# A change to a kernel

A Trainium2 kernel in raw Bass. Each change is traced through the code before it is run; then its result is given, and at the end why.

## The inputs

From the reference program:

~~~python
D_MODEL = 1024
BATCH = 1
SEQ = 128
DEPTH = 2
DEC_BATCH = 1
DEC_SEQ = 512
PAST_LEN = 128
GRID_W = 64
ROPE_BASE = 10000.0
EPS = 1e-6
Q_BLOCK = 128
H_M = 4
DK_M = 64
DV_M = 128
MLSTM_CHUNK = 64
F_BIAS = 3.0
H_A = 8
Q_RANK = 384
KV_RANK = 256
NOPE_A = 64
ROPE_A = 32
V_A = 64
H_D = 4
DK_D = 64
DV_D = 128
D_FF = 4 * D_MODEL
IN_SPLITS = (H_M * DK_M, H_M * DK_M, H_M * DV_M, H_M * DV_M, 4 * H_M,
             Q_RANK, KV_RANK, ROPE_A,
             H_D * 2 * DK_D, H_D * 2 * DK_D, H_D * DV_D,
             3 * D_MODEL)
IN_COLS = (2 * H_M * DK_M + 2 * H_M * DV_M + 4 * H_M + Q_RANK + KV_RANK + ROPE_A
           + 4 * H_D * DK_D + H_D * DV_D + 3 * D_MODEL)
kernel_name = "hybrid_mlstm_mla_diffattn_dit_step"
~~~

The reference program's inputs, by name, type and shape:

~~~text
x_prompt: float32 [1, 128, 1024]
x_sample: float32 [1, 512, 1024]
c: float32 [1, 1024]
cache_mla_ckv: float32 [1, 2, 128, 256]
cache_mla_krope: float32 [1, 2, 128, 32]
cache_diff_k: float32 [1, 2, 128, 4, 128]
cache_diff_v: float32 [1, 2, 128, 4, 128]
state_mlstm_C: float32 [1, 2, 2, 4, 64, 128]
state_mlstm_n: float32 [1, 2, 2, 4, 64]
state_mlstm_m: float32 [1, 2, 2, 4]
c_ctx: float32 [1024]
w_mod: float32 [2, 1024, 6144]
b_mod: float32 [2, 6144]
norm1_g: float32 [2, 1024]
w_in: float32 [2, 1024, 6832]
mlstm_gate_b: float32 [2, 16]
mlstm_norm_g: float32 [2, 512]
mla_q_norm_g: float32 [2, 384]
mla_w_q_up: float32 [2, 384, 768]
mla_kv_norm_g: float32 [2, 256]
mla_w_kv_up: float32 [2, 256, 1024]
diff_lambda: float32 [2, 4, 64]
diff_norm_g: float32 [2, 512]
w_br_mlstm: float32 [2, 512, 1024]
w_br_mla: float32 [2, 512, 1024]
w_br_diff: float32 [2, 512, 1024]
w_out: float32 [2, 1024, 1024]
norm2_g: float32 [2, 1024]
w_ff1: float32 [2, 1024, 4096]
w_ff2: float32 [2, 4096, 1024]
final_norm_g: float32 [1024]
~~~

## The kernel

This version passes the check below. Parts that the changes do not touch are left out, as marked.

~~~python
import math
from contextlib import ExitStack
import numpy as np
import concourse.bass as bass
from concourse import mybir
D = 1024
CTX, LAT, PAST = 128, 512, 128
DEPTH = 2
T = CTX + LAT
TK = T + PAST
HALF = T // 2
P = 128
KD = D // P
H_M, DK_M, DV_M = 4, 64, 128
H_A, NOPE, ROPE, V_A = 8, 64, 32, 64
Q_RANK, KV_RANK = 384, 256
KQ, KKV = Q_RANK // P, KV_RANK // P
H_D, DK_D, DV_D = 4, 64, 128
D_FF = 4 * D
EPS = 1e-6
GRID_W = 64
# ... lines 22 to 27 left out
MOD_CHUNKS = 6
# ... lines 29 to 36 left out
RAW, SPLIT = 4, 2
# ... lines 38 to 56 left out
USE_ORDER = [("norm1", 1), ("mv", 2), ("mg", 1), ("mq", 2), ("mk", 2), ("mo", 1), ("bc", 3), ("mo", 1), ("bc", 3),
             ("ms", 1), ("mo", 1), ("ms", 1), ("mo", 1), ("ms", 18), ("acq", KQ), ("mt", H_M), ("merge_m", 2),
             ("ckv", KKV), ("merge_m", 14), ("qup", 8), ("kr", 1), ("kvn", 4), ("kvv", 3), ("ma", H_A * 5),
             ("dq", 8), ("dv", 2), ("da", H_D * 10), ("merge_a", 16), ("merge_d", 16),
# ... lines 61 to 88 left out
    at, out = 0, {}
# ... lines 90 to 99 left out
PAST_C, PAST_W = _columns([("ckv", KKV * PAST), ("kr", PAST), ("dk", 4 * PAST), ("dv", H_D * DV_D)])
NEG = -1e30
def unit(n):
    g, side = divmod(n, 2)
    d, pair = g % 2, g // 2
    h = 2 * pair + side
    return g, d, h, pair, 64 * side
LATE = 4
def key_tiles(d):
    return (0, 1, 2, 3, LATE) if d == 0 else (3, 2, 1, 0, LATE)
def span(d, j):
    if j == LATE:
# ... lines 112 to 114 left out
for _d in range(2):
    _at = 0
    for _j in range(LATE + 1):
# ... lines 118 to 120 left out
def trunk(nc, xT, condT, consts, small_d, past_d, first_d, w_d, yT, o_ckv, o_kr, o_dk, o_dv, o_C, o_m):
# ... lines 122 to 124 left out
    with ctx:
        base = [(nc.sbuf_base + 63) // 64 * 64]
        def at(name, shape, offset, dt=f32):
            return nc.alloc_sbuf_tensor_at(name, shape, dt, offset=offset)
# ... lines 129 to 132 left out
        def sem(name):
            return ctx.enter_context(nc.semaphore(name))
# ... lines 135 to 146 left out
        cols = sb("cols", [P, 32])
        mod_row = sb("mod_row", [P, 2, 256])
        rs = sb("rs", [P, T])
        sq = sb("sq", [P, 2, T])
        t1, t2 = sb("t1", [P, T]), sq[:, 1, :]
        stage = sb("stage", [P, 2, T])
        A0 = base[0]
        first_mod = at("first_mod", [P, MOD_A, BLK], A0)
        qm, km = at("qm", [P, 2, T], A0), at("km", [P, 2, T], A0 + 5120)
        q_map = [stage, sq]
        vm = at("vm", [P, 5, H_M, DV_1], A0 + 10240)
        om_hi, om_lo = at("om_hi", [P, 4, T], A0, f32r), at("om_lo", [P, 4, T], A0 + 10240, f32r)
        mo_th = at("mo_th", [P, 4, T], A0 + 20672)
        ea = at("ea", [P, 4, E_W], A0 + 30912)
        rows = [at("row0", [ROWS, T], A0 + 53440), at("row1", [ROWS, T], A0 + 56000), t1[0:ROWS, :], rs[0:ROWS, :],
                at("row4", [ROWS, T], A0 + 58560), at("row5", [ROWS, T], A0 + 61120)]
        c_new = at("c_new", [P, 4, DV_1], A0 + 53440)
        acol, ecol = at("acol", [P, 5, ROWS], A0 + 63680), at("ecol", [P, 6, ROWS], A0 + 64448)
        ktok, kw = at("ktok", [P, 256], A0 + 65344), at("kw", [P, 4, P], A0 + 66368)
        more_bcd = at("more_bcd", [P, 2, T], A0 + 68416)
        bcd = [sq[:, 0, :], sq[:, 1, :], more_bcd[:, 0, :], more_bcd[:, 1, :]]
        rden, ssq = at("rden", [P, 2, 6], A0 + 73536), at("ssq", [P, H_M, 5], A0 + 73600)
        rms = at("rms", [P, H_M, 5], A0 + 73728)
        q_a, o_a = at("q_a", [96, H_A, T], A0), at("o_a", [P, 4, T], A0)
        k_a = at("k_a", [96, H_A, TK], A0 + 20480)
        qn_hi, qn_lo = at("qn_hi", [P, KQ, T], A0 + 20480, f32r), at("qn_lo", [P, KQ, T], A0 + 28160, f32r)
        acq = at("acq", [P, KQ, T], A0 + 35840)
        oa_hi, oa_lo = at("oa_hi", [P, 4, T], A0 + 50176, f32r), at("oa_lo", [P, 4, T], A0 + 60416, f32r)
        v_a, ckv = at("v_a", [P, 6, 512], A0 + 45056), at("ckv", [P, KKV, TK], A0 + 45056)
        ckv_hi, ckv_lo = at("ckv_hi", [P, KKV, TK], A0 + 57344, f32r), at("ckv_lo", [P, KKV, TK], A0 + 63488, f32r)
        prob_a = at("prob_a", [P, 2, T], A0 + 57344)
        probT_a = at("probT_a", [P, 4, 5, P], A0 + 62464)
        q_d, k_d = at("q_d", [P, 4, T], A0), at("k_d", [P, 4, TK], A0 + 10240)
# ... lines 180 to 185 stand in the diff
        two = ctx.enter_context(nc.psum_tensor("two", [P, 2, 512], f32))
        last_two = ctx.enter_context(nc.psum_tensor("last_two", [P, 2, 512], f32))
        one = [last_two[:, b, :] for b in range(2)]
        def c_(name, rows_=slice(0, P)):
            return cst[rows_, CONST[name][0]:CONST[name][1]]
        def s_(name, rows_=slice(0, P)):
# ... lines 192 to 195 left out
        masks = [c_("mask_f"), c_("mask_b")]
        def slots(n):
            return (two, last_two)[n % 2][:, :, 0:3 * (DV_M + 1)].rearrange("p b (s e) -> p b s e", e=DV_M + 1)
        def num_slot(n, i):
            return slots(n)[:, i // 3, i % 3, :]
        def tokens(i):
# ... lines 202 to 208 stand in the diff
        ready, free = [sem("ready_a"), sem("ready_b")], [sem("free_a"), sem("free_b")]
        cond_loaded = sem("cond_loaded")
        x_loaded, cst_loaded, small_loaded = sem("x_loaded"), sem("cst_loaded"), sem("small_loaded")
        early_loaded = sem("early_loaded")
        first_mod_loaded = [sem(f"first_mod_loaded{i}") for i in range(MOD_A // 4)]
        started = sem("started")
        cond_done = sem("cond_done")
        q_map_ready = sem("q_map_ready")
        gather_done, small_sum = sem("gather_done"), sem("small_sum")
        row_copied, row_turned = sem("row_copied"), sem("row_turned")
        silu_done, mod_kept = sem("silu_done"), sem("mod_kept")
        head_sum, head_sum_free = sem("head_sum"), sem("head_sum_free")
        sq_ready, sq_used = sem("sq_ready"), sem("sq_used")
        rs_ready, rs_used = sem("rs_ready"), sem("rs_used")
        whole, hi_done, lo_done = sem("whole"), sem("hi_done"), sem("lo_done")
        src_ready = sem("src_ready")
        vm_ready, qk_ready, mo_ready = sem("vm_ready"), sem("qk_ready"), sem("mo_ready")
# ... lines 226 to 239 left out
        pT_ready, pT_copied, o_ready, o_copied = sem("pT_ready"), sem("pT_copied"), sem("o_ready"), sem("o_copied")
# ... lines 241 to 249 left out
        def wait_ready(e, l, i, more=0):
            e.wait_ge(ready[i % 2], l * (USES // 2) + more + i // 2 + 1)
        def halves(t, n=HALF):
            return t[:, :, 0:n]
        def two_parts(ap, n=HALF):
            return ap.rearrange("p (a t) -> p a t", t=n)
# ... lines 256 to 262 stand in the diff
            return (0, CTX) if t == LATE else (CTX, TK)
        def queries(t):
            return (0, CTX) if t == LATE else (CTX + P * t, CTX + P * t + P)
        block = ctx.enter_context(nc.Block())
        @block.sync
        def _(sp):
# ... lines 269 to 283 left out
        def _(pool):
# ... lines 285 to 293 left out
            def weighted_queries(l, g):
                pool.wait_ge(inter_ready, l * 4 + g + 1)
                nc.gpsimd.tensor_tensor(stage[:, g % 2, 0:LAT], stage[:, g % 2, 0:LAT], qm[:, g // 2, CTX:T],
# ... lines 297 to 321 left out
        def _(pe):
# ... lines 323 to 325 left out
            def project(l, uses, first_block, tiles, nk, hi, lo, n=HALF, arrived=None):
                for p in range(tiles * nk):
                    m, k = divmod(p, nk)
                    b, q = divmod(p, 8)
                    slot, col = (first_block + b) % SPLIT, P * q
# ... lines 331 to 337 left out
                    for h in range(2):
                        ps = t[:, h, 0:n]
                        wh, wl = w_hi[:, slot, col:col + P], w_lo[:, slot, col:col + P]
# ... lines 341 to 369 left out
            def sums(l, use, first_sq, n, gathered=None, off=0):
                wait_free(pe, l, use, off)
                t, b, _ = buf(use)
                for k in range(n) if gathered is None else (0, n - 1):
                    src = sq[:, k % 2, :]
                    if gathered is not None and k == 0:
                        src = t1
# ... lines 377 to 385 left out
            def head_sums(l, name, heads):
                for h in heads:
# ... lines 388 to 391 left out
                    for a in range(2):
                        last = mm((two, last_two)[h % 2][:, a, 0:HALF], ones, sq[:, h % 2, a * HALF:(a + 1) * HALF],
                                  start=True, stop=True)
                    last.then_inc(head_sum, 1)
            def small_sums(l, t, first_sq, n):
                for k in range(n):
                    pe.wait_ge(sq_ready, l * SQUARES + first_sq + k + 1)
                    for h in range(2):
                        last = mm(t[:, h, 0:HALF], ones, sq[:, k % 2, h * HALF:(h + 1) * HALF],
# ... lines 401 to 415 left out
            def mod_turn(l, c, out):
                q = l * MOD_CHUNKS + c
                pe.wait_ge(row_copied, q + 1)
                for j in range(2):
                    last = nc.tensor.transpose(out[:, P * j:P * j + P], mod_row[:, q % 2, P * j:P * j + P], ident)
                last.then_inc(row_turned, 1)
            def mod_beside(l):
# ... lines 423 to 437 stand in the diff
                if m == 0:
                    pe.wait_ge(o_copied, (l - 1) * 16 + 8)
                if k == 0:
                    pe.wait_ge(row_copied, l * MOD_CHUNKS + q)
                mod_block(l, KD * q + k, one[0][:, 0:256])
                mod_block(l, KD * q + k + 1, one[0][:, 0:256])
                if k == 2 and q:
                    mod_turn(l, q - 1, one[1][:, 0:256])
# ... lines 446 to 457 left out
                    if pair_hook:
                        pair_hook(p)
            def attend(l, name, maps, side, unit0, set0, q_of, k_of, v_of, heads, prob, probT, beside=None):
                units = attention_units(heads, side)
                def scores(i):
                    h, t = units[i]
                    q0, q1 = queries(t)
                    k0, k1 = keys(t)
                    if maps == 2 and t == 0:
                        pe.wait_ge(q_map_ready, l * H_D + h + 1)
                    for m in range(maps):
                        use = USE[name][maps * i + m]
                        wait_free(pe, l, use)
                        ps, b, _ = buf(use)
                        n = (k1 - k0) // (1 if t == LATE else 2)
                        for c in range((k1 - k0) // n):
                            last = mm(ps[:, c, 0:n], q_of(h, m)[:, q0:q1], k_of(h, m)[:, k0 + c * n:k0 + c * n + n],
                                      start=True, stop=True)
                        last.then_inc(ready[b], 1)
                def turn(i):
                    h, t = units[i]
                    if maps == 2 and i == 0:
                        pe.wait_ge(v_copied, l * 2 + 2)
                    pe.wait_ge(p_ready, l * 60 + unit0 + i + 1)
                    if i:
                        pe.wait_ge(pT_copied, l * 60 + unit0 + i)
                    src = prob_tile(prob, maps, i, 0)
                    for c in range(1 if t == LATE else 5):
                        out = two[:, 0, P * c:P * c + P] if c < 4 else two[:, 1, 0:P]
                        last = nc.tensor.transpose(out, src[:, P * c:P * c + P], ident)
                    last.then_inc(pT_ready, 1)
                def values(j):
                    p, t = divmod(j, 5)
                    pe.wait_ge(pT_copied, l * 60 + unit0 + side * (j + 1))
                    if p and t in (0, LATE):
                        pe.wait_ge(o_copied, l * 16 + 2 * (set0 + p) - (t == 0))
                    m = P // side
                    for c in range(1 if t == LATE else 5):
                        for g in range(side):
                            turned = probT[:, (side * j + g) % (2 * side), c, :]
                            r = slice(m * g, m * g + m)
                            if t == LATE:
                                last = mm(one[1][r, 0:CTX], v_of(side * p + g, 0), turned, start=True, stop=True)
                            else:
                                last = mm(one[0][r, P * t:P * t + P], v_of(side * p + g, c + 1), turned,
# ... lines 503 to 519 stand in the diff
                    pe.wait_ge(silu_done, 1)
                    for k in range(KD):
                        mod_block(0, k, two[:, 0, 0:256])
                    sums(0, USE["norm1"][0], FIRST_SQ["norm1"], KD, 1)
                    for k in range(KD):
                        mod_block(0, KD + k, two[:, 1, 0:256])
                    mod_turn(0, 0, last_two[:, 0, 0:256])
                    mod_turn(0, 1, last_two[:, 1, 0:256])
# ... lines 528 to 555 left out
                def broadcast(i):
# ... lines 557 to 564 left out
                    for h, o, a, z in pieces:
                        for d in range(2):
                            r = slice(32 * d, 32 * d + H_M)
# ... lines 568 to 570 left out
                def m_scores(g, i):
# ... lines 572 to 578 left out
                    for side in range(2):
                        r = slice(64 * side, 64 * side + 64)
                        last = mm(t[:, side, 0:q1 - q0], km[r, pair, s0:s0 + P], qm[r, pair, q0:q1],
                                  start=True, stop=True)
                    last.then_inc(ready[b], 1)
                def m_values(n):
                    g, d, h, pair, par = unit(n)
                    r = slice(par, par + 64)
# ... lines 587 to 594 left out
                    for i in key_tiles(d)[0:4]:
# ... lines 596 to 598 left out
                        mm(out, stage[r, g % 2, P * i:P * i + P], C0[r, 2 * d + pair, 0:DV_M + 1],
# ... lines 600 to 604 left out
                    a = E_AT[d][LATE]
                    mm(num_slot(n, LATE), A[:, a:a + CTX], vm[:, 0, h, 0:DV_M + 1], start=True, stop=True)
# ... lines 607 to 677 left out
                attend(l, "ma", 1, 2, 0, 0, lambda h, m: q_a[:, h, :], lambda h, m: k_a[:, h, :],
                       lambda h, c: v_a[:, c, V_A * h:V_A * h + V_A], H_A, prob_a, probT_a, mod_beside(l))
# ... lines 680 to 682 left out
                        mod_pair(l + 1, m)
                project_tokens(l, USE["dv"], FIRST_BLOCK["dv"])
                if l + 1 < DEPTH:
                    pe.wait_ge(mod_kept, (l + 1) * MOD_CHUNKS + 1)
                    mod_turn(l + 1, 1, one[1][:, 0:256])
                    pe.wait_ge(mod_kept, (l + 1) * MOD_CHUNKS + 2)
                pe.wait_ge(roped, l * 11 + 11)
                pe.wait_ge(past_loaded, l * 64 + 64)
                attend(l, "da", 2, 1, 40, 4, lambda h, m: q_map[h % 2][:, m, :], lambda h, m: k_d[:, h, :],
                       lambda h, c: v_d[:, c, P * h:P * h + P], H_D, prob_d, probT_d)
                def behind_pair_a(p):
                    if p == 0:
                        pe.wait_ge(o_copied, l * 16 + 16)
                    head_sums(l, "dn", (p,))
                merge(l, "merge_a", oa_hi, oa_lo, "oa", None, behind_pair_a)
                merge(l, "merge_d", od_hi, od_lo, "od")
                project(l, USE["wout"], FIRST_BLOCK["wout"], 8, KD, act_hi, act_lo,
                        arrived=lambda k: l * SPLITS + FIRST_SPLIT["y"] + k + 1)
# ... lines 701 to 713 left out
        def _(act):
            f = nc.scalar.activation
            def squares(l, first_sq, tiles, sources_wait=True, only=None):
                for k, ap in enumerate(tiles):
# ... lines 718 to 723 left out
                    f(sq[:, k % 2, :], ap, ACT.Square).then_inc(sq_ready, 1)
            def inverse_root(l, use, norm, n):
# ... lines 726 to 728 left out
                f(two_parts(rs[:, :]), halves(t), ACT.Ln, bias=eps, scale=1.0 / n).then_inc(free[b], 1)
                act.drain()
                f(rs[:, :], rs[:, :], ACT.Exp, scale=-0.5).then_inc(rs_ready, 1)
            def small_root(l, t, norm, n):
                act.wait_ge(rs_used, l * N_NORMS + norm + 1)
                act.wait_ge(small_sum, l * 2 + norm - NORMS["kn"] + 1)
                f(two_parts(rs[:, :]), halves(t), ACT.Ln, bias=eps, scale=1.0 / n)
                act.drain()
                f(rs[:, :], rs[:, :], ACT.Exp, scale=-0.5).then_inc(rs_ready, 1)
            def head_square(l, name, tiles, h):
                act.wait_ge(src_ready, l * N_SOURCES + SOURCES[name] + h + 1)
                f(sq[:, h % 2, :], tiles[:, h, :], ACT.Square).then_inc(sq_ready, 1)
            def head_root(l, name, h):
                act.wait_ge(rs_used, l * N_NORMS + NORMS[name] + h + 1)
                act.wait_ge(head_sum, l * 4 + h + 1)
                f(two_parts(rs[:, :]), halves((two, last_two)[h % 2]), ACT.Ln, bias=eps, scale=1.0 / P)\
                    .then_inc(head_sum_free, 1)
                act.drain()
                f(rs[:, :], rs[:, :], ACT.Exp, scale=-0.5).then_inc(rs_ready, 1)
# ... lines 748 to 754 left out
            def gate(l, name, first_gate, m):
# ... lines 756 to 759 left out
                f(two_parts(stage[:, m % 2, :]), halves(t), ACT.Tanh, scale=0.5).then_inc(free[b], 1)
                act.drain().then_inc(gate_ready, 1)
            def merge(l, name, first_gate, start=0, behind=None):
                for m in range(start, 8):
                    gate(l, name, first_gate, m)
                    if behind:
                        behind(m)
            def attend(l, name, maps, side, unit0, set0, heads, prob, probT, exp0, beside=None):
# ... lines 768 to 779 stand in the diff
                            out, src = dst[:, 0:CTX], ps[:, 0, 0:CTX]
                        else:
                            out, src = two_parts(dst), halves(ps)
                        f(out, src, ACT.Exp, bias=neg_max[:, col:col + 1],
                          accum_out=row_sum[:, col:col + 1]).then_inc(free[b], 1)
                        act.drain().then_inc(exped, 1)
                def copyT(i):
                    h, t = units[i]
                    act.wait_ge(pT_ready, l * 60 + unit0 + i + 1)
                    if i >= 2 * side:
                        act.wait_ge(o_ready, l * 60 + unit0 + side * (i // side - 1))
                    n = CTX if t == LATE else T
# ... lines 792 to 804 stand in the diff
                act.dma_start(small[:, :], small_d[l]).then_inc(small_loaded, 16)
            def lambda_exps(l):
                act.wait_ge(lam_sums, l + 1)
                f(lam_tmp[:, 0:2], lam_tmp[:, 0:2], ACT.Exp).then_inc(lam_exps, 1)
            def keep_row(l, c, src):
                q = l * MOD_CHUNKS + c
                act.wait_ge(mod_block_used, KD * (q + 1))
                if q >= 2:
                    act.wait_ge(row_turned, q - 1)
# ... lines 814 to 820 stand in the diff
                for k in range(KD):
                    act.wait_ge(whole, l * SPLITS + FIRST_SPLIT[split_name] + k + 1)
                    for g, a, b in GROUPS:
                        last = f(act_hi[:, k, a:b], y[:, k, a:b], ACT.Identity,
                                 bias=mods[:, l, first_shift + k, g:g + 1])
                    last.then_inc(hi_done, 1)
# ... lines 827 to 834 left out
            f(t1[:, 0:32 * KD].rearrange("p (k g) -> p k g", g=32), cond[:, :, :], ACT.Tanh, scale=0.5).then_inc(cond_done, 1)
# ... lines 836 to 838 left out
            for l in range(DEPTH):
# ... lines 840 to 877 left out
                def weights_of_state(g):
# ... lines 879 to 882 left out
                    for n in (2 * g, 2 * g + 1):
                        _, d, h, _, par = unit(n)
                        r = slice(par, par + 64)
                        last = f(stage[r, g % 2, 0:LAT], bc_all[r, H_M * d + h, CTX:T], ACT.Exp,
                                 bias=s_("m0", r)[:, H_M * d + h:H_M * d + h + 1])
                    last.then_inc(inter_ready, 1)
                def exps(g):
                    d = g % 2
                    for j in key_tiles(d):
                        for n in (2 * g, 2 * g + 1):
# ... lines 893 to 896 left out
                            bias = acol[:, 0 if j == LATE else j + 1, row:row + 1]
                            a, (q0, q1), own = E_AT[d][j], span(d, j), 0 if j == LATE else CTX + P * j
# ... lines 899 to 904 left out
                def keep_values(n):
                    g, d, h, pair, par = unit(n)
                    r = slice(par, par + 64)
# ... lines 908 to 984 left out
                for m in range(8):
# ... lines 986 to 992 left out
                    else:
                        if m >= 6:
                            act.wait_ge(roped, l * 11 + 1)
                        f(two_parts(stage[:, m % 2, :]), halves(t), ACT.Copy, scale=scale).then_inc(free[b], 1)
# ... lines 997 to 1004 left out
                f(two_parts(stage[64:128, 0, :]), halves(t)[64:128], ACT.Copy).then_inc(free[b], 1)
                act.drain().then_inc(raw_kept, 1)
                act.dma_start(o_kr[l], stage[64:96, 0, 0:CTX]).then_inc(kr_stored, 16)
# ... lines 1008 to 1015 left out
                attend(l, "ma", 1, 2, 0, 0, H_A, prob_a, probT_a, 0, rows_beside(l))
                if l + 1 < DEPTH:
                    act.wait_ge(mod_kept, l * MOD_CHUNKS + MOD_CHUNKS)
# ... lines 1019 to 1021 left out
                round_tiles(l, "oa", [(oa_hi[:, k, :], o_a[:, k, :]) for k in range(4)])
                act.wait_ge(lo_done, l * SPLITS + FIRST_SPLIT["oa"] + 4)
                act.dma_start(v_d[:, 5, :], past_d[l, :, PAST_C["dv"][0]:PAST_C["dv"][1]]).then_inc(past_loaded, 16)
                act.dma_start(k_d[:, :, T:TK], past_d[l, :, PAST_C["dk"][0]:PAST_C["dk"][1]]
                              .rearrange("p (k t) -> p k t", t=PAST)).then_inc(past_loaded, 16)
                for m in range(8):
# ... lines 1028 to 1031 left out
                    f(two_parts(stage[:, m % 2, :]), halves(t), ACT.Copy, scale=DK_D ** -0.5 if m < 4 else 1.0)\
                        .then_inc(free[b], 1)
                    act.drain().then_inc(raw_kept, 1)
                    if l + 1 < DEPTH and m in (4, 7):
                        keep_row(l + 1, m // 7, one[0][:, 0:256])
                act.wait_ge(roped, l * 11 + 11)
                act.dma_start(o_dk[l], k_d[:, :, 0:CTX]).then_inc(diff_stored, 16)
# ... lines 1039 to 1045 left out
                attend(l, "da", 2, 1, 40, 4, H_D, prob_d, probT_d, 40)
                act.wait_ge(diff_stored, l * 32 + 32)
                def behind_gate_a(m):
                    if m % 2:
                        h = m // 2
                        head_square(l, "dn", q_d, h)
                        head_root(l, "dn", h)
                        head_hi(l, "od", q_d, od_hi, h)
# ... lines 1054 to 1060 left out
                def relu(c, m):
# ... lines 1062 to 1065 left out
                    f(two_parts(sq[:, m % 2, :]), halves(t), ACT.Relu).then_inc(free[b], 1)
                    act.drain().then_inc(relu_ready, 1)
                def round_ff(c, m):
                    act.wait_ge(whole, l * SPLITS + c * 8 + (FIRST_SPLIT["ff"] + m + 1))
                    f(ff_hi[:, m, :], stage[:, m % 2, :], ACT.Copy).then_inc(hi_done, 1)
# ... lines 1071 to 1081 left out
        def _(dve):
# ... lines 1083 to 1086 left out
            def gather(l, first_sq, k):
                if 0 < k < KD - 1:
                    dve.wait_ge(sq_ready, l * SQUARES + first_sq + k + 1)
                    v.tensor_tensor(t1[:, :], sq[:, 0, :] if k == 1 else t1[:, :], sq[:, k % 2, :], ALU.add)\
# ... lines 1091 to 1094 left out
            def merge(l, name, first_gate, behind=None):
                for m in range(8):
# ... lines 1097 to 1100 left out
                    dst = y[:, m, :] if first_gate == 0 else t1[:, :]
                    v.scalar_tensor_tensor(two_parts(dst), two_parts(stage[:, m % 2, :]), 1.0, halves(t), ALU.add,
                                           ALU.mult).then_inc(free[b], 1)
                    dve.drain()
                    if first_gate == 0:
                        dve.drain().then_inc(y_done, 1)
                    else:
                        v.tensor_tensor(y[:, m, :], y[:, m, :], t1[:, :], ALU.add).then_inc(y_done, 1)
                        dve.drain()
                    if first_gate == 16:
                        dve.drain().then_inc(whole, 1)
                    if behind:
                        behind(m)
            def attend(l, name, maps, side, unit0, set0, heads, prob, exp0, out, lay_out=None, beside=None):
                units = attention_units(heads, side)
                def maxes(i):
                    h, t = units[i]
                    for m in range(maps):
# ... lines 1119 to 1132 stand in the diff
                    p0 = prob_tile(prob, maps, i, 0)[:, 0:n]
                    if maps == 1:
                        v.tensor_scalar(p0, p0, row_sum[:, c0:c0 + 1], None, ALU.mult).then_inc(p_ready, 1)
                    else:
                        p1 = prob_tile(prob, maps, i, 1)[:, 0:n]
                        v.tensor_scalar(p1, p1, row_sum[:, c0 + 1:c0 + 2], neg_lam, ALU.mult, ALU.mult)
                        dve.drain()
                        v.scalar_tensor_tensor(p0, p0, row_sum[:, c0:c0 + 1], p1, ALU.mult, ALU.add)\
                            .then_inc(p_ready, 1)
                    dve.drain()
                def outputs(j):
                    p, t = divmod(j, 5)
                    if t >= LATE - 1:
                        dve.wait_ge(o_ready, l * 60 + unit0 + side * (j + 1))
# ... lines 1147 to 1153 stand in the diff
                        if maps == 2 and t == LATE and h + 2 < heads:
# ... lines 1155 to 1162 stand in the diff
            for s, n in ((free[0], 1), (free[1], 1), (rs_used, 1), (y_done, 2), (relu_used, 2)):
                v.memset(cols[:, 0:1], 0.0).then_inc(s, n)
                dve.drain()
            v.memset(cols[:, 0:1], 0.0).then_inc(started, 1)
            dve.wait_ge(cond_done, 1)
            silu = t1[:, 0:32 * KD].rearrange("p (k g) -> p k g", g=32)
# ... lines 1169 to 1171 left out
            v.memset(cols[:, 0:32], 0.0)
            dve.drain()
            def start_lambda(l):
                dve.wait_ge(small_loaded, l * 16 + 16)
                lam = s_("lam").rearrange("p (a d) -> p a d", d=DK_D)
                v.tensor_tensor(t1[:, 0:64], lam[:, 0, :], lam[:, 1, :], ALU.mult)
                v.tensor_tensor(t1[:, 64:128], lam[:, 2, :], lam[:, 3, :], ALU.mult)
                dve.drain()
                v.tensor_reduce(lam_tmp[:, 0:2], t1[:, 0:128].rearrange("p (a d) -> p a d", d=64), AX.X, ALU.add)\
# ... lines 1181 to 1188 left out
            def keep_mod(l, q, c, src):
                dve.wait_ge(row_turned, l * MOD_CHUNKS + q + 1)
# ... lines 1191 to 1193 left out
                                .to_broadcast([P, 4, 2, 2]), ALU.add)
                dve.drain()
                if c == 1:
                    keep_scale(l, scale1, 1, "n1")
                if c == 4:
                    keep_scale(l, scale2, 4, "n2")
# ... lines 1200 to 1207 stand in the diff
                v.scalar_tensor_tensor(scale[:, :, :], mods[:, l, 8 * j:8 * j + 8, :], 1.0,
                                       s_(g).unsqueeze(2).to_broadcast([P, KD, 2]), ALU.add, ALU.mult)
                dve.drain()
            def scale_x(scale, m):
                for g, a, b in GROUPS:
                    v.tensor_scalar(y[:, m, a:b], x[:, m, a:b], scale[:, m, g:g + 1], None, ALU.mult)
                dve.drain()
            def shift_and_split(l, norm, split_name, first_shift, scaled=True):
                dve.wait_ge(rs_ready, l * N_NORMS + NORMS[norm] + 1)
                for k in range(KD + 1):
                    if k < KD:
                        if scaled:
                            v.tensor_tensor(y[:, k, :], y[:, k, :], rs[:, :], ALU.mult).then_inc(whole, 1)
                        else:
                            for g, a, b in GROUPS:
                                last = v.scalar_tensor_tensor(y[:, k, a:b], x[:, k, a:b], scale1[:, k, g:g + 1],
                                                              rs[:, a:b], ALU.mult, ALU.mult)
# ... lines 1225 to 1233 left out
                v.memset(cols[:, 31:32], 0.0).then_inc(rs_used, 1)
            for l in range(DEPTH):
# ... lines 1236 to 1291 left out
                def products(g, i):
# ... lines 1293 to 1298 left out
                    for n in (2 * g, 2 * g + 1):
# ... lines 1300 to 1302 left out
                        if j == LATE:
# ... lines 1304 to 1310 left out
                def divisors(n):
# ... lines 1312 to 1326 left out
                    if d:
# ... lines 1328 to 1331 left out
                        rows_ = slice(par, par + 64)
# ... lines 1333 to 1374 left out
                def norm_behind(m):
                    if m == 3:
                        dve.wait_ge(rs_ready, l * N_NORMS + NORMS["kn"] + 1)
                        dve.wait_ge(past_loaded, l * 64 + 16)
                        for k in range(KKV):
                            v.scalar_tensor_tensor(ckv[:, k, 0:T], ckv[:, k, 0:T], s_("ng_kv")[:, k:k + 1], rs[:, :],
# ... lines 1381 to 1384 left out
                    if m == 5:
                        dve.wait_ge(rs_ready, l * N_NORMS + NORMS["qn"] + 1)
                        for k in range(KQ):
                            v.scalar_tensor_tensor(acq[:, k, :], acq[:, k, :], s_("ng_q")[:, k:k + 1], rs[:, :], ALU.mult,
# ... lines 1389 to 1394 left out
                for j in range(2):
                    dve.wait_ge(raw_kept, l * 11 + j + 1)
                    v.tensor_tensor(t1[:, CTX:T], stage[:, 0, CTX:T], c_("cos_a"), ALU.mult)
                    v.tensor_tensor(t2[:, CTX:T], stage[:, 1, CTX:T], c_("sin_a"), ALU.mult)
                    dve.drain()
                    for g in range(4):
                        r = slice(32 * g, 32 * g + 32)
                        v.tensor_tensor(q_a[64:96, 4 * j + g, CTX:T], t1[r, CTX:T], t2[r, CTX:T], ALU.add)
                        v.tensor_copy(q_a[64:96, 4 * j + g, 0:CTX], stage[r, 0, 0:CTX])
                    dve.drain().then_inc(roped, 1)
                dve.wait_ge(raw_kept, l * 11 + 3)
                v.tensor_tensor(t1[64:96, CTX:T], stage[64:96, 0, CTX:T], c_("cos_a", slice(64, 96)), ALU.mult)
                v.tensor_tensor(t2[64:96, CTX:T], stage[96:128, 0, CTX:T], c_("sin_a", slice(96, 128)), ALU.mult)
                dve.drain()
                v.tensor_tensor(k_a[64:96, 0, CTX:T], t1[64:96, CTX:T], t2[64:96, CTX:T], ALU.add)
                v.tensor_copy(k_a[64:96, 0, 0:CTX], stage[64:96, 0, 0:CTX])
                dve.drain()
                dve.wait_ge(past_loaded, l * 64 + 32)
                for h in range(1, H_A):
                    v.tensor_copy(k_a[64:96, h, :], k_a[64:96, 0, :])
                dve.drain().then_inc(roped, 1)
                dve.wait_ge(ckv_stored, l * 16 + 16)
                for i in range(3):
                    use = USE["kvv"][i]
                    wait_ready(dve, l, use)
                    t, b, _ = buf(use)
                    v.tensor_copy(v_a[:, 2 * i:2 * i + 2, :], t[:, :, :]).then_inc(free[b], 1)
                dve.drain().then_inc(v_copied, 1)
                attend(l, "ma", 1, 2, 0, 0, H_A, prob_a, 0, o_a, None, mods_beside(l))
                for k in range(4):
                    dve.drain().then_inc(whole, 1)
                    dve.drain()
                for k in range(4):
                    remainder(l, "oa", k, oa_lo[:, k, :], o_a[:, k, :], oa_hi[:, k, :])
                for m in range(8):
                    dve.wait_ge(raw_kept, l * 11 + 3 + m + 1)
                    dst = q_d[:, m, :] if m < 4 else k_d[:, m - 4, :]
                    src = stage[:, m % 2, :]
                    v.tensor_tensor(t1[:, CTX:T], src[:, CTX:T], c_("cos_d"), ALU.mult)
                    for g in range(4):
                        r, o = slice(32 * g, 32 * g + 32), slice(32 * (g ^ 1), 32 * (g ^ 1) + 32)
                        v.tensor_tensor(t2[o, CTX:T], src[r, CTX:T], c_("sin_d", r), ALU.mult)
                    v.tensor_copy(dst[:, 0:CTX], src[:, 0:CTX])
                    dve.drain()
                    v.tensor_tensor(dst[:, CTX:T], t1[:, CTX:T], t2[:, CTX:T], ALU.add)
                    dve.drain().then_inc(roped, 1)
                    if l + 1 < DEPTH and m == 6:
                        dve.wait_ge(small_loaded, (l + 1) * 16 + 16)
                        keep_mod(l + 1, 0, FIRST_CHUNKS[0], one[1][:, 0:256])
                for tile in q_map:
                    for m in range(2):
                        other = 64 * (1 - m)
                        v.memset(tile[other:other + 64, m, :], 0.0)
                def lay_out(h):
                    for m in range(2):
                        r = slice(64 * m, 64 * m + 64)
                        v.tensor_copy(q_map[h % 2][r, m, :], q_d[r, h, :])
                    dve.drain().then_inc(q_map_ready, 1)
                lay_out(0)
                lay_out(1)
                if l + 1 < DEPTH:
                    keep_mod(l + 1, 1, FIRST_CHUNKS[1], one[1][:, 0:256])
                attend(l, "da", 2, 1, 40, 4, H_D, prob_d, 40, q_d, lay_out)
                for h in range(H_D):
                    dve.drain().then_inc(src_ready, 1)
                    dve.drain()
                def norm_head(m):
                    if m % 2:
                        h = m // 2
                        dve.wait_ge(rs_ready, l * N_NORMS + NORMS["dn"] + h + 1)
                        v.scalar_tensor_tensor(q_d[:, h, :], q_d[:, h, :], g_diff[:, h:h + 1], rs[:, :], ALU.mult,
                                               ALU.mult).then_inc(whole, 1)
                        dve.drain().then_inc(rs_used, 1)
                        remainder(l, "od", h, od_lo[:, h, :], q_d[:, h, :], od_hi[:, h, :])
# ... lines 1469 to 1492 left out
                for c in range(FF_CHUNKS):
# ... lines 1494 to 1496 left out
                    for m in range(9):
                        if m < 8:
                            dve.wait_ge(relu_ready, l * 32 + c * 8 + (m + 1))
                            v.tensor_tensor(stage[:, m % 2, :], sq[:, m % 2, :], sq[:, m % 2, :], ALU.mult)\
                                .then_inc(whole, 1)
                            dve.drain().then_inc(relu_used, 1)
                        if m:
                            remainder(l, "ff", c * 8 + m - 1, ff_lo[:, m - 1, :], stage[:, (m - 1) % 2, :],
# ... lines 1505 to 1519 left out
            for k in range(KD):
                v.scalar_tensor_tensor(x[:, k, :], x[:, k, :], s_("fin")[:, k:k + 1], rs[:, :], ALU.mult, ALU.mult)\
# ... lines 1522 to 1535 left out
def _blocks(i, l):
# ... lines 1537 to 1544 left out
    qu = i["mla_w_q_up"][l].reshape(Q_RANK, H_A, NOPE + ROPE)
# ... lines 1546 to 1548 left out
    ku = i["mla_w_kv_up"][l].reshape(KV_RANK, H_A, NOPE + V_A)
# ... lines 1550 to 1568 left out
def _small(i, l):
    s = np.zeros((P, SMALL_W), np.float32)
    def put(name, a, r=slice(0, P)):
# ... lines 1572 to 1578 left out
    for d in range(2):
        r = slice(32 * d, 32 * d + H_M)
# ... lines 1581 to 1587 left out
    c0 = np.zeros((P, 4, DV_1), np.float32)
    for n in range(UNITS):
        _, d, h, pair, par = unit(n)
        c0[par:par + 64, 2 * d + pair, 0:DV_M] = i["state_mlstm_C"][0, l, d, h]
        c0[par:par + 64, 2 * d + pair, DV_M] = i["state_mlstm_n"][0, l, d, h]
    put("C0", c0.reshape(P, -1))
# ... lines 1594 to 1603 left out
def _constants():
    s = np.zeros((P, CONST_W), np.float32)
    def put(name, a, r=slice(0, P)):
        s[r, CONST[name][0]:CONST[name][1]] = a
    t = np.arange(LAT)
    row, col = (t // GRID_W).astype(np.float32), (t % GRID_W).astype(np.float32)
    for name, dim in (("d", DK_D), ("a", ROPE)):
        quarter = dim // 4
        inv = np.float32(ROPE_BASE) ** (-np.arange(quarter, dtype=np.float32) / np.float32(quarter))
        ang = np.concatenate([row[:, None] * inv, col[:, None] * inv], axis=-1).astype(np.float32)
# ... lines 1614 to 1628 left out
def kernel(**inputs):
# ... lines 1630 to 1656 left out
    dk = r["out_dk"].transpose(0, 3, 2, 1).reshape(1, DEPTH, CTX, H_D, 2 * DK_D)
    dv = r["out_dv"].reshape(1, DEPTH, CTX, H_D, DV_D)
# ... lines 1659 to 1662 left out
~~~

## The check

Each version is built for the chip and then run in the instruction-level simulator with its race detector on. The run must end, and the outputs must be finite and agree with the reference within bounds. A version can fail by a data race, a semaphore race, a deadlock, NaN or inf, wrong values, a read of memory that it has not written, or a refusal by the build. The simulator fills memory that was never written with NaN and refuses most reads of bytes that still belong to an earlier tile.

## Change 1, to the kernel above

~~~diff
--- before.py
+++ after.py
@@ -180,6 +180,7 @@
         v_d = at("v_d", [P, 6, 512], A0 + 22528)
         prob_d = at("prob_d", [P, 4, T], A0 + 34816)
         probT_d = at("probT_d", [P, 2, 5, P], A0 + 45056)
+        more_prob = at("more_prob", [P, 2, T], A0 + 50176)
         od_hi, od_lo = at("od_hi", [P, 4, T], A0 + 10240, f32r), at("od_lo", [P, 4, T], A0 + 20480, f32r)
         ff_hi, ff_lo = at("ff_hi", [P, 8, T], A0, f32r), at("ff_lo", [P, 8, T], A0 + 20480, f32r)
         big = [ctx.enter_context(nc.psum_tensor(f"big{b}", [P, 2, 512], f32)) for b in range(2)]
@@ -202,7 +203,7 @@
             return slice(0, CTX) if i == LATE else slice(CTX + P * i, CTX + P * i + P)
         g_half, g_diff, neg_lam = cols[:, 0:4], cols[:, 4:8], cols[:, 8:9]
         lam_tmp = cols[:, 9:12]
-        neg_max, row_sum = cols[:, 12:16], cols[:, 16:20]
+        neg_max, row_sum = cols[:, 12:20], cols[:, 20:28]
         raw_loaded = [sem(f"raw_loaded{i}") for i in range(RAW)]
         mod_block_used = sem("mod_block_used")
         split_ready, block_used = sem("split_ready"), sem("block_used")
@@ -256,7 +257,11 @@
         PARTS = [(0, 0, 0, CTX), (1, 0, CTX, HALF), (1, 1, 0, HALF)]
         GROUPS = [(0, 0, CTX), (1, CTX, T)]
         def prob_tile(prob, maps, i, m):
-            return prob[:, maps * (i % 3) + m, :] if i % 3 < 2 else (t1, rs)[m]
+            if i % 4 < 2:
+                return prob[:, maps * (i % 4) + m, :]
+            if maps == 1:
+                return (t1, rs)[i % 4 - 2]
+            return (t1, rs)[m] if i % 4 == 2 else more_prob[:, m, :]
         def attention_units(heads, side):
             return [(side * p + g, t) for p in range(heads // side) for t in range(5) for g in range(side)]
         def keys(t):
@@ -423,15 +428,15 @@
                 def hook(i):
                     p, at = divmod(i, 10)
                     q = 2 + p
-                    if p < 4 and 4 <= at < 8:
-                        if at == 4:
+                    if p < 4 and 5 <= at < 9:
+                        if at == 5:
                             pe.wait_ge(mod_kept, l * MOD_CHUNKS + q)
                             if p:
                                 pe.wait_ge(o_copied, l * 16 + 2 * p)
-                        for k in (2 * at - 8, 2 * at - 7):
+                        for k in (2 * at - 10, 2 * at - 9):
                             mod_block(l, KD * q + k, one[1][:, 256:512])
-                    if p < 4 and at == 9:
-                        mod_turn(l, q, one[1][:, 256:512])
+                    if i >= 10 and at == 0:
+                        mod_turn(l, q - 1, one[1][:, 256:512])
                 return hook
             def mod_pair(l, m):
                 q, k = divmod(2 * m, KD)
@@ -503,17 +508,17 @@
                                           start=c == 0, stop=c == 4)
                     last.then_inc(o_ready, side)
                 n = len(units)
-                for i in range(-1, n + 2):
+                for i in range(-1, n + 3):
                     if i + 1 < n:
                         scores(i + 1)
                     if beside and 0 <= i:
                         beside(i)
-                    if 0 <= i - 1 < n:
-                        turn(i - 1)
-                    if 0 <= i - 2 and (i - 2) % side == side - 1:
-                        if beside and i % 10 == 1:
-                            pe.wait_ge(mod_kept, l * MOD_CHUNKS + 3 + (i - 11) // 10)
-                        values((i - 2) // side)
+                    if 0 <= i - 2 < n:
+                        turn(i - 2)
+                    if 0 <= i - 3 and (i - 3) % side == side - 1:
+                        if beside and i % 10 == 2:
+                            pe.wait_ge(mod_kept, l * MOD_CHUNKS + 3 + (i - 12) // 10)
+                        values((i - 3) // side)
             pe.wait_ge(started, 1)
             for l in range(DEPTH):
                 if l == 0:
@@ -768,12 +773,12 @@
                 units = attention_units(heads, side)
                 def exps(i):
                     h, t = units[i]
-                    if i >= 3:
-                        act.wait_ge(pT_ready, l * 60 + unit0 + i - 2)
+                    if i >= 4:
+                        act.wait_ge(pT_ready, l * 60 + unit0 + i - 3)
                     for m in range(maps):
                         use = USE[name][maps * i + m]
                         ps, b, _ = buf(use)
-                        col = 2 * (i % 2) + m
+                        col = 2 * (i % 4) + m
                         act.wait_ge(maxed, l * 80 + exp0 + maps * i + m + 1)
                         dst = prob_tile(prob, maps, i, m)
                         if t == LATE:
@@ -792,13 +797,13 @@
                     f(probT[:, i % (2 * side), :, :].rearrange("p c q -> p (c q)")[:, 0:n],
                       two[:, :, :].rearrange("p a c -> p (a c)")[:, 0:n], ACT.Copy).then_inc(pT_copied, 1)
                 n = len(units)
-                for i in range(-1, n + 1):
-                    if i >= 1 and maps == 1:
-                        copyT(i - 1)
+                for i in range(-1, n + 2):
+                    if i >= 2 and maps == 1:
+                        copyT(i - 2)
                     if i + 1 < n:
                         exps(i + 1)
-                    if i >= 1 and maps == 2:
-                        copyT(i - 1)
+                    if i >= 2 and maps == 2:
+                        copyT(i - 2)
                     if beside and i >= 0:
                         beside(i)
             def load_small(l):
@@ -814,7 +819,7 @@
                 f(mod_row[:, q % 2, :], src, ACT.Copy).then_inc(row_copied, 1)
             def rows_beside(l):
                 def hook(i):
-                    if i % 10 == 8:
+                    if i % 10 == 9 and i < 40:
                         keep_row(l, 2 + i // 10, one[1][:, 256:512])
                 return hook
             def shifted_hi(l, split_name, first_shift):
@@ -1119,14 +1124,14 @@
                         use = USE[name][maps * i + m]
                         wait_ready(dve, l, use)
                         ps, b, _ = buf(use)
-                        col = 2 * (i % 2) + m
+                        col = 2 * (i % 4) + m
                         src = ps[:, 0, 0:CTX] if t == LATE else halves(ps)
                         v.tensor_reduce(neg_max[:, col:col + 1], src, AX.X if t == LATE else AX.XY, ALU.max,
                                         negate=True).then_inc(maxed, 1)
                 def normalise(i):
                     h, t = units[i]
                     n = CTX if t == LATE else T
-                    c0 = 2 * (i % 2)
+                    c0 = 2 * (i % 4)
                     dve.wait_ge(exped, l * 80 + exp0 + maps * (i + 1))
                     v.reciprocal(row_sum[:, c0:c0 + maps], row_sum[:, c0:c0 + maps])
                     dve.drain()
@@ -1147,7 +1152,7 @@
                         v.tensor_copy(*((out[:, p, 0:CTX], one[1][:, 0:CTX]) if t == LATE else
                                         (out[:, p, CTX:T], one[0][:, :]))).then_inc(o_copied, 1)
                 n = len(units)
-                for i in range(-1, n + 3):
+                for i in range(-1, n + 4):
                     if i + 1 < n:
                         maxes(i + 1)
                         h, t = units[i + 1]
@@ -1155,8 +1160,8 @@
                             lay_out(h + 2)
                     if 0 <= i < n:
                         normalise(i)
-                    if i >= side + 2 and i % side == 0:
-                        outputs((i - side - 2) // side)
+                    if i >= side + 3 and (i - 1) % side == 0:
+                        outputs((i - side - 3) // side)
                     if beside and i >= 0:
                         beside(i)
                 dve.drain()
@@ -1200,8 +1205,8 @@
                 dve.drain().then_inc(mod_kept, 1)
             def mods_beside(l):
                 def hook(i):
-                    if i % 10 == 9 and i < 40:
-                        q = 2 + i // 10
+                    if i % 10 == 0 and 10 <= i <= 40:
+                        q = 1 + i // 10
                         keep_mod(l, q, q, one[1][:, 256:512])
                 return hook
             def keep_scale(l, scale, j, g):
~~~

### Trace

**Step 1. Hunks in order.**
- `more_prob`: new SBUF tile `[P, 2, T]` at A0+50176.
- `neg_max`/`row_sum`: four columns each become eight, `cols[:, 12:20]` and `cols[:, 20:28]`.
- `prob_tile`: three slots become four. For maps 1 the extra slots are t1 and rs. For maps 2 they are (t1, rs) and `more_prob`.
- PE `mod_beside` hook: blocks move to at 5..8, and `mod_turn` moves to at 0 of the next ten.
- PE loop: turn lags by 2, values by 3, and the `mod_kept` wait moves to i%10==2.
- ACT `exps`: waits for `pT_ready` i-3 from i=4, with columns by i%4.
- ACT loop: `copyT(i-2)`, one more trip.
- `rows_beside`: at 9 with i<40.
- DVE `maxes`/`normalise`: columns by i%4.
- DVE loop: outputs one trip later.
- `mods_beside`: at i = 10, 20, 30, 40.

**Step 2. Loop ends.** For "ma", n=40 and side=2.
- PE runs i=-1..42: turn(39) at i=41, values(19) at i=42 since 39%2==1.
- ACT runs to 41: copyT(39) at 41.
- DVE runs to 43: outputs((43-5)//2=19).

For "da", n=20 and side=1: turn(19) at 21, values(19) at 22, copyT(19) at 21, outputs(19) at 23. All units are served.

**Step 3. Does the modulation chain in "ma" deadlock?**
- PE blocks for p=0 run at i=5..8, with k = 0,1 to 6,7.
- ACT `keep_row` runs in trip 9, after copyT(7) and exps(10).
- copyT(7) needs turn(7), at PE i=9. exps(10) needs maxes(10) in DVE trip 9, which needs scores(10) at PE i=9.
- PE i=10 issues scores(11), then `mod_turn(l, 2, ...)`, which waits for that row. Everything the row needs is already issued.
- DVE trip 10 runs maxes(11), normalise(10), then keep_mod with q=1+1=2.
- PE i=12 waits for `mod_kept` l*6+3, which is the count after q=2.

In the last ten, ACT trip 39 keeps row 5, PE i=40 turns q-1=5, DVE trip 40 keeps q=5, and PE i=42 waits for l*6+6. No cycle.

**Step 4. Can accumulation or bank sharing in one[1] go wrong?** The Trainium skill's PSUM page says a `first_mm` clears the bits of the whole bank over the written quadrants. A LATE `values` uses `start=True` on `one[1][r, 0:CTX]`, so it must not fall among the blocks. values(4) is at i=12, values(9) at 22; the blocks are at 5..8 and 15..18, so there is no overlap.

The LATE copy by DVE is outputs(4), trip 13. PE at i=15 waits `o_copied, l * 16 + 2 * p`, which is 2 for p=1 and covers both copies of pair 0. Reads by keep_row and keep_mod are held off from later PE writes by `row_copied` and `mod_kept`. No collision appears.

**Step 5. Values and probT order.** copyT(8) in ACT trip 10 waits for `o_ready` 2*(4-1)=6, from values(2) at PE i=8. values(5) at i=14 wants `o_copied` 1, from outputs(3) in DVE trip 11, which waits for `o_ready` 8 from values(3) at i=10. In "da", copyT(i) needs values(i-2), at PE trip i+1, before turn(i) at trip i+2. These complete.

**Step 6. Statistics columns.** maxes(i) overwrites the column of unit i-4. It waits for scores(i), whose buffer needed `free` from exps(i-2) in "ma", and from the previous unit in "da". So exps(i-4) has read its bias. exps(i) overwrites `row_sum` after `pT_ready` i-3, meaning turn(i-4) is done and normalise(i-4) before it. Columns 20..27 are below the visible memset of column 31. Whether an omitted line uses columns 20..27 is not printed.

**Step 7. rs as a probability slot in "ma".** First use is unit 3. The last printed earlier reader is DVE's `acq` normalisation, earlier on DVE than maxes(3), whose `maxed` ACT awaits. Unit 39 reads rs last; ACT's copyT(39) waits for that `pT_ready` before any later ACT write. Closed on the printed lines.

**Step 8. Who owns the bytes of `more_prob`?** Size: 2*640*4 = 5120, so A0+50176..55296. `probT_d` is 45056 + 2*5*128*4 = 50176, so it just abuts. `prob_d` is 34816 + 10240 = 45056, clear. `v_a` spans 45056..57344, but its last readers are in "ma", before "da" starts.

`oa_hi` is `at("oa_hi", [P, 4, T], A0 + 50176, f32r)`: 50176..60416. So `more_prob[:, 0, :]` is `oa_hi[:, 0, :]`, and `more_prob[:, 1, :]` is `oa_hi[:, 1, :]`.

**Step 9. Is `oa_hi` live during "da"?** ACT writes it after "ma", with `round_tiles(l, "oa", [(oa_hi[:, k, :], o_a[:, k, :]) for k in range(4)])`, before the "dq" tiles. PE reads it in `merge(l, "merge_a", oa_hi, oa_lo, "oa", None, behind_pair_a)`, which follows `attend(l, "da", ...)` in the PE program. `USE_ORDER` also puts "da" before "merge_a". No printed line writes `oa_hi` again between "da" and the merge. It is live throughout.

**Step 10. What lands there.** In "da", i%4==3 selects units 3, 7, 11, 15, 19. ACT `exps` writes both maps there, and DVE rescales them. Unit 15 has t=0, so it covers all 640 columns of both tiles. Unit 19 has t=4 (LATE) and rewrites 0..127. At the merge, two of the four tiles of `oa_hi` hold differential-attention probabilities, while `oa_lo` still holds remainders of the MLA output. Half the contraction in the MLA output product is wrong, in both layers.

**Step 11. Is it a race instead?** The overwrite comes after ACT's `lo_done` wait, so DVE's remainder reads are done. PE reaches the merge after turn(19), which waited for `p_ready`, itself after `exped`. All writes are ordered before the merge's reads. The bytes were written and are finite: exponentials of scores minus the maximum, scaled by reciprocals. So neither NaN nor unwritten memory arises. The tile is placed by explicit offset among many deliberate overlaps, so the printed lines give no reason for a refusal.

**Step 12. Weighing.** The schedule shift, the columns and the PSUM order close. The clobbered `oa_hi` is certain on every schedule and is fully ordered. It should show as finite values that differ from the reference.

Verdict before the run: it gives wrong values (chance of passing: 3 in 100).

### Result

The version read memory that it had not written, or went out of bounds.

~~~text
RuntimeError: Attempt to read data for sbuf tensor oa_hi_96 (id: 53) accessed memory that's potentially conflicting with
  - more_prob_109 (line 128, 
~~~

## Trying a fix

Steps 8 and 9 found this fault. The message names `oa_hi` as the tensor read and `more_prob` as the conflicting one: both start at A0+50176, and `merge_a` still needs `oa_hi`. The trailing 128 is a source line; the cut hides the rest.

~~~diff
--- before.py
+++ after.py
@@ -181,5 +181,4 @@
         prob_d = at("prob_d", [P, 4, T], A0 + 34816)
         probT_d = at("probT_d", [P, 2, 5, P], A0 + 45056)
-        more_prob = at("more_prob", [P, 2, T], A0 + 50176)
         od_hi, od_lo = at("od_hi", [P, 4, T], A0 + 10240, f32r), at("od_lo", [P, 4, T], A0 + 20480, f32r)
         ff_hi, ff_lo = at("ff_hi", [P, 8, T], A0, f32r), at("ff_lo", [P, 8, T], A0 + 20480, f32r)
@@ -260,7 +259,7 @@
             if i % 4 < 2:
                 return prob[:, maps * (i % 4) + m, :]
-            if maps == 1:
-                return (t1, rs)[i % 4 - 2]
-            return (t1, rs)[m] if i % 4 == 2 else more_prob[:, m, :]
+            if m:
+                return prob[:, 2 * (i % 2) + 1, :]
+            return (t1, rs)[i % 4 - 2]
         def attention_units(heads, side):
             return [(side * p + g, t) for p in range(heads // side) for t in range(5) for g in range(side)]
~~~

PE transposes only map 0, which keeps four slots in `prob_d`, `t1` and `rs`. Map 1 alternates between two tiles: `maxes(i)` follows `normalise(i - 2)` and its drain, and `exps(i)` waits for `maxed`. No new bytes are needed, and `oa_hi` stays intact. `rs` now lives until `turn(19)`, which `copyT(19)` awaits before `head_root` writes it. A fault in left-out lines or hidden behind the first remains possible, but a pass is likely. Chance of passing: 88 in 100.

The patched version passed the check.

The pass confirms that nothing written in "da" lies over `oa_hi` any more, and that two alternating map-1 tiles suffice in the simulator; the version was not run on a chip. The patch cures the fault and adds no wait. It gives up four separate map-1 tiles, though `maxed` already held `exps(i)` behind `normalise(i - 2)`. The two hunks passed together, so neither is proven alone.

## Why change 1 failed

The deciding rule is in the check's text: the simulator "refuses most reads of bytes that still belong to an earlier tile". It acts on ownership at the read, before any output is compared, so it does not help that the overwriting writes are ordered before the read and leave finite values.

Before the change no "da" tile reached past A0+50176: the three probability slots lay in `prob_d`, `t1` and `rs`.

A chip would be harmed: by the printed addresses, `merge_a` would multiply probabilities left in half of its high part. The failing version was not run on a chip.

The trace in hindsight. Steps 8 to 10 reached the cause with correct numbers. Step 11 went wrong: "The bytes were written and are finite ... So neither NaN nor unwritten memory arises." It assumed that an ordered overwrite of finite bytes can surface only as wrong values. Its last sentence, that "the printed lines give no reason for a refusal", looked only at the placement and not at the later read, to which the printed check applies its rule on tile ownership.

Step 12 repeated the error by ranking wrong values first; the refused read comes earlier. On a chip its account of the damage stands. The loop ends of step 2 and the `o_copied` and `o_ready` numbers of steps 4 and 5 hold. No second fault showed: the patched version keeps the shifted schedule and the wider columns, and it passed.

To carry over. When a new tile is placed at a fixed offset over another that is still to be read, compare byte ranges and lifetimes; if the old name is read after the new tile has been written, with no rewrite of the old one between, expect this simulator to refuse most such reads before any values are compared.
